# A change to a kernel

A Trainium2 kernel in Tile. Each change is traced through the code before it is run; then its result is given, and at the end why.

## The inputs

From the reference program:

~~~python
D_MODEL = 1024
BATCH = 1
SEQ = 256
DEPTH = 2
GRID_W = 64
CTX_LEN = 256
N_EVEN = (DEPTH + 1) // 2
N_ODD = DEPTH // 2
N_MOD = 6
EPS = 1e-6
NEG_BIG = -1e9
LB_MIN = 1e-30
HG_WIDTH = D_MODEL // 2
HG_HEAD_DIM = 128
HG_HEADS = HG_WIDTH // HG_HEAD_DIM
HG_CHUNK = 64
RG_WIDTH = D_MODEL - HG_WIDTH
RG_BLOCKS = 8
RG_BLOCK = RG_WIDTH // RG_BLOCKS
RG_CONV = 4
RG_C = 8.0
EVEN_SPLITS = (HG_WIDTH, HG_WIDTH, HG_WIDTH, HG_WIDTH, HG_WIDTH, RG_WIDTH, RG_WIDTH)
EVEN_IN = 5 * HG_WIDTH + 2 * RG_WIDTH
NA_HEADS = 16
NA_HEAD_DIM = D_MODEL // NA_HEADS
NA_KR = 8
NA_KC = 16
NA_QB = 16
NA_CB = NA_QB + NA_KC
D_FF = 2816
N_EXPERTS = 8
TOP_K = 2
D_FF_EXPERT = 2816
kernel_name = "hybrid_hgrn2_rglru_natten_moe_dit"
_drawn_inputs = setup_inputs
def setup_inputs(seed: int = 0) -> dict:
    key = jax.random.key(seed)
    keys = iter(jax.random.split(key, 40))
    f32 = jnp.float32
    D = D_MODEL
    def nrm(shape, scale):
        return jax.random.normal(next(keys), shape, f32) * scale
    def gain(shape):
        return 1.0 + nrm(shape, 0.1)
    a0 = jax.random.uniform(next(keys), (N_EVEN, 2, RG_WIDTH), f32, 0.9, 0.999)
    p0 = a0 ** (1.0 / RG_C)
    return {
        "x": nrm((BATCH, SEQ, D), 1.0),
        "c": nrm((BATCH, D), 1.0),
        "ctx": nrm((BATCH, CTX_LEN, D), 1.0),
        "c_ctx": nrm((D,), 1.0),
        "w_mod": nrm((DEPTH, D, N_MOD * D), 0.5 * D ** -0.5),
        "b_mod": nrm((DEPTH, N_MOD * D), 0.05),
        "norm_mix_g": gain((DEPTH, D)),
        "norm_ffn_g": gain((DEPTH, D)),
        "ev_w_in": nrm((N_EVEN, D, EVEN_IN), D ** -0.5),
        "ev_w_out": nrm((N_EVEN, D, D), D ** -0.5),
        "hg_lb_logits": nrm((N_EVEN, 2, HG_WIDTH), 1.0),
        "hg_onorm_g": gain((N_EVEN, HG_WIDTH)),
        "rg_conv_w": nrm((N_EVEN, RG_CONV, RG_WIDTH), RG_CONV ** -0.5),
        "rg_conv_b": nrm((N_EVEN, RG_WIDTH), 0.1),
        "rg_wa": nrm((N_EVEN, 2, RG_BLOCKS, RG_BLOCK, RG_BLOCK), RG_BLOCK ** -0.5),
        "rg_ba": nrm((N_EVEN, 2, RG_WIDTH), 0.1),
        "rg_wx": nrm((N_EVEN, 2, RG_BLOCKS, RG_BLOCK, RG_BLOCK), RG_BLOCK ** -0.5),
        "rg_bx": nrm((N_EVEN, 2, RG_WIDTH), 0.1),
        "rg_lambda": jnp.log(p0) - jnp.log1p(-p0),
        "na_w_qkv": nrm((N_ODD, D, 3 * D), D ** -0.5),
        "na_w_o": nrm((N_ODD, D, D), D ** -0.5),
        "na_q_g": gain((N_ODD, NA_HEAD_DIM)),
        "na_k_g": gain((N_ODD, NA_HEAD_DIM)),
        "na_rpb": nrm((N_ODD, NA_HEADS, 2 * NA_KR - 1, 2 * NA_KC - 1), 0.5),
        "ffn_w1": nrm((N_EVEN, D, D_FF), D ** -0.5),
        "ffn_w3": nrm((N_EVEN, D, D_FF), D ** -0.5),
        "ffn_w2": nrm((N_EVEN, D_FF, D), D_FF ** -0.5),
        "moe_router": nrm((N_ODD, D, N_EXPERTS), D ** -0.5),
        "moe_w1": nrm((N_ODD, N_EXPERTS, D, D_FF_EXPERT), D ** -0.5),
        "moe_w3": nrm((N_ODD, N_EXPERTS, D, D_FF_EXPERT), D ** -0.5),
        "moe_w2": nrm((N_ODD, N_EXPERTS, D_FF_EXPERT, D), D_FF_EXPERT ** -0.5),
    }
def setup_inputs(seed=0):
    import zlib
    import numpy as np
    out = dict(_drawn_inputs(seed))
    spreads = {}
    factors = {'hg_onorm_g': 3.46,
     'rg_ba': 4.349,
     'rg_bx': 3.129,
     'na_q_g': 7.579,
     'na_k_g': 8.0,
     'na_rpb': 4.793}
    for name, (base, spread) in spreads.items():
        noise = np.random.default_rng([zlib.crc32(name.encode()), seed]).standard_normal(out[name].shape)
        drawn = base * np.exp(spread * noise) if base else spread * noise
        out[name] = jnp.asarray(drawn.astype(out[name].dtype))
    for name, factor in factors.items():
        out[name] = (out[name] * factor).astype(out[name].dtype)
    return out
~~~

## The kernel

This version passes the check below. Parts that the changes do not touch are left out, as marked.

~~~python
from collections import deque
from contextlib import ExitStack, contextmanager
import numpy as np
import concourse.bass as bass
import concourse.tile as tile
from concourse import mybir
F32 = mybir.dt.float32
F32R = mybir.dt.float32r
I32 = mybir.dt.int32
U32 = mybir.dt.uint32
U8 = mybir.dt.uint8
AF = mybir.ActivationFunctionType
# ... lines 13 to 15 left out
D = 1024
KT = D // 128
NTOK = 512
NL = 256
# ... lines 20 to 22 left out
NE = 8
CAP = 96
EBLOCKS = [512, 512, 384]
RING = 4
NHI = 6
RING2 = 5
AHEAD = 150
# ... lines 30 to 35 stand in the diff
def _vec_layout():
    off = 0
    for name, n in (("c", 16), ("bm0", 48), ("bm1", 32), ("gm0", 8), ("gf0", 8), ("gm1", 8), ("lbl", 8), ("onorm", 4),
                    ("convw", 16), ("convb", 4), ("ba", 8), ("bx", 8), ("lam", 8), ("qg", 1), ("kg", 1),
                    ("invd", 1), ("invh", 1), ("eps", 1), ("sel", 2)):
# ... lines 41 to 44 left out
def sub(ap, off, dims):
    return bass.AP(tensor=ap.tensor, offset=ap.offset + off, ap=[ap.ap[0]] + [list(d) for d in dims])
def body(tc, A, out):
# ... lines 48 to 50 left out
    def sb(name, side="left"):
        return tc.tile_pool(name=name, bufs=1, side=side, reuse_waits="tile")
    const = ctx.enter_context(sb("const"))
    ring = ctx.enter_context(tc.tile_pool(name="ring", bufs=RING))
    wp = ctx.enter_context(tc.tile_pool(name="wp", bufs=NHI))
    banks = {}
    def psum_phase(**bufs):
        if "x" in banks:
            banks["x"].close()
        banks.clear()
        banks["x"] = x = ExitStack()
        banks["pool"] = x.enter_context(tc.tile_pool(name="ps", bufs=1, space=PSUM, reuse_waits="tile"))
        banks["bufs"] = bufs
    def ps(tag, n=512):
        t = banks["pool"].tile([128, 512], F32, name="ps_" + tag, tag=tag, bufs=banks["bufs"][tag])
        return t[:, :n] if n != 512 else t
    psum_phase(mm=4, hg=2, md=1, x=1)
    vec = const.tile([128, NVEC], F32, name="vec")
    sp.dma_start(vec, A["vec"])
    def V(name, a=0, n=None):
        o, m = _VEC[name]
        return vec[:, o + a:o + a + (m if n is None else n)]
    ident = const.tile([128, 128], F32, name="ident")
    sp.dma_start(ident, A["ident"])
    hT = A["hT"].rearrange("(k p) t -> p k t", p=128)
# ... lines 76 to 82 stand in the diff
    def chunk(src):
        turns.append(turns.pop(0))
        n, c = src.shape[1:]
        if turns[-1] is not wp:
            raw = turns[-1].tile([128, 2048], F32, name="raw", tag="raw")
            v = raw[:, :n * c].rearrange("p (n c) -> p n c", n=n)
# ... lines 89 to 91 left out
        for i, tag in ((0, "whi"), (n // 2, "wlo")):
            raw = wp.tile([128, 1024], F32, name=tag, tag=tag)[:, :n // 2 * c].rearrange("p (n c) -> p n c", c=c)
            sp.dma_start(raw, src[:, i:i + n // 2, :])
            v += [raw[:, k, :] for k in range(n // 2)]
        return v
    def halves(v):
        k, c = v.shape[1:]
        hi = wp.tile([128, 1024], F32R, name="whi", tag="whi")[:, :k * c].rearrange("p (k c) -> p k c", k=k)
        lo = wp.tile([128, 1024], F32R, name="wlo", tag="wlo")[:, :k * c].rearrange("p (k c) -> p k c", k=k)
        with tc.high_priority(offset=AHEAD if len(turns) == 1 else AHEAD2):
            latest[:] = act.copy(hi, v), dve.tensor_tensor(lo, v, hi.bitcast(F32), op=OP.subtract)
        return hi, lo
    latest = []
    @contextmanager
    def behind(*ops):
        with ExitStack() as x:
            for op in ops or latest:
                x.enter_context(tc.issue_after(op.ins))
            yield
    def weights(src, kt, cols, by):
        v = stream(src, kt, cols)
        if by == "k":
            return [halves(v[:, i * kt // 2:(i + 1) * kt // 2, :]) for i in range(2)]
        return [halves(v[:, :, i * cols // 2:(i + 1) * cols // 2]) for i in range(2)]
    def mm3(o, sh, sl, mh, ml, start, stop):
        pe.matmul(o, sh, mh, start=start, stop=False)
        pe.matmul(o, sh, ml, start=False, stop=False)
        pe.matmul(o, sl, mh, start=False, stop=stop)
    def split(hi, lo, src):
        return act.copy(hi, src), dve.tensor_tensor(lo, src, hi.bitcast(F32), op=OP.subtract)
    modp = ctx.enter_context(tc.tile_pool(name="modp", bufs=2))
    cond = const.tile([128, KT, 32], F32, name="cond")
    dve.memset(cond, 0.0)
    csig = cond[:, :, 0:2]
    cv = V("c").rearrange("p (k c) -> p k c", c=2)
# ... lines 127 to 137 stand in the diff
    def mod_finish():
        while pending:
            layer, blk, row = pending.pop()
            if by_feature(layer, blk):
                q = ps("x")
                for i in range(4):
                    pe.transpose(q[:, 128 * i:128 * i + 128], row[:, 128 * i:128 * i + 128], ident)
                m = modc[layer][:, 4 * blk:4 * blk + 4, :]
                dve.tensor_reduce(m, q.rearrange("p (a g b) -> p a b g", a=4, g=4)[:, :, 0:2, :], axis=AX.X, op=OP.add)
                dve.tensor_tensor(m, m, V("bm%d" % layer, 4 * blk, 4)[:, :, None].to_broadcast([128, 4, 2]), op=OP.add)
            else:
                p = ps("x")
                pe.matmul(p, selr, row[0], start=True, stop=False)
                pe.matmul(p, selr, row[1], start=False, stop=True)
                r = {2: gt1r, 4: GF, 5: gt2r}[blk // 2][:, 512 * (blk % 2):512 * (blk % 2) + 512]
# ... lines 153 to 171 stand in the diff
        if background and next(background[0], background) is background:
            background.pop(0)
    def finish():
        while background:
            step()
    def gain_cols(name, layer, which, gname):
        g = const.tile([128, KT, 2], F32, name=name)
        dve.scalar_tensor_tensor(g, modc[layer][:, 8 * which:8 * which + 8, :], 1.0,
                                 V(gname)[:, :, None].to_broadcast([128, KT, 2]), op0=OP.add, op1=OP.mult)
        return g
    def rstd_rows(acc, inv_n, n=4):
        cp = ps("hg", n)
        for j in range(n):
            pe.matmul(cp[:, j:j + 1], acc[:, 128 * j:128 * j + 128], inv_n, start=True, stop=True)
        r = rsqrt(cp, n, 1.0, modp)
        bp = ps("hg", 128 * n)
        for j in range(n):
            pe.matmul(bp[:, 128 * j:128 * j + 128], r[:, j:j + 1].to_broadcast([128, 128]), ident,
                      start=True, stop=True)
        return bp
    def rsqrt(x, n, scale, tp):
        v, y, b = (tp.tile([128, n], F32, name=f"rsq{i}", tag=f"rsq{i}_{n}", bufs=2) for i in range(3))
        dve.tensor_scalar(v, x, scale, EPS, op0=OP.mult, op1=OP.add)
        dve.tensor_scalar(y.bitcast(I32), v.bitcast(I32), -0.5, 1597463007.0, op0=OP.mult, op1=OP.add)
        for _ in range(3):
            dve.tensor_tensor(b, y, y, op=OP.mult)
            dve.scalar_tensor_tensor(b, b, -0.5, v, op0=OP.mult, op1=OP.mult)
# ... lines 199 to 207 stand in the diff
            else:
# ... lines 209 to 214 stand in the diff
        for k in ks:
            u = tp.tile([128, NL], F32, name="u", tag="u", bufs=4)
            shift = modc[layer][:, 8 * which_shift + k, 1 - s:2 - s]
            dve.scalar_tensor_tensor(u, h[:, k, c], G[:, k, 1 - s:2 - s], rstd, op0=OP.mult, op1=OP.mult)
            act.activation(uhi[:, k, c], u, AF.Identity, bias=shift)
            dve.scalar_tensor_tensor(ulo[:, k, c], u, shift, uhi[:, k, c].bitcast(F32), op0=OP.add, op1=OP.subtract)
    def norm_T(tp, *a):
        with tc.high_priority():
            for s in range(2):
                modulate(tp, a[0], stream_rstd(tp, a[0], s), s, range(KT), *a[1:])
    upx = ExitStack()
    up = upx.enter_context(sb("up"))
    Uhi = up.tile([128, KT, NTOK], F32R, name="Uhi", tag="Uhi")
    Ulo = up.tile([128, KT, NTOK], F32R, name="Ulo", tag="Ulo")
    w_in = A["w_in"]
    with sb("n0") as tp:
# ... lines 231 to 242 stand in the diff
            for k in range(4 * kk, 4 * kk + 4):
# ... lines 244 to 250 stand in the diff
            pp = [ps("mm"), ps("mm")]
            for n, s in ((NL, 0), (NL, 1)) if m == streams else ((NTOK, 0),):
                t = slice(n * s, n * s + n)
                for i, (hi, lo) in enumerate(w2):
                    for n_, k in enumerate(order):
                        mm3(pp[i][:, t], hi[:, k, :], lo[:, k, :], Uhi[:, k, t], Ulo[:, k, t], n_ == 0, n_ == KT - 1)
                    use(m + i, pp[i], t)
            step()
    def proj_N(w, col, tiles, use, n=2):
        for half in range(n):
            w2 = weights(w[:, col + 256 * half:col + 256 * half + 256], KT, 256, "k")
            for t in tiles:
                p = ps("mm", 256)
                tt = slice(128 * t, 128 * t + 128)
                for k in range(KT):
                    hi, lo = (x[:, k % 4, :] for x in w2[k // 4])
                    pe.matmul(p, Uhi[:, k, tt], hi, start=k == 0, stop=False)
                    pe.matmul(p, Uhi[:, k, tt], lo, start=False, stop=False)
                    pe.matmul(p, Ulo[:, k, tt], hi, start=False, stop=k == KT - 1)
                use(t, half, p)
# ... lines 271 to 277 left out
    with sb("mk", "right") as kp:
        xor = kp.tile([128, 128], F32, name="xor")
        ge = kp.tile([128, 8, 128], U8, name="ge")
        sp.dma_start(xor, A["xor"])
# ... lines 282 to 288 left out
    lam = V("lam")
# ... lines 290 to 307 left out
    RA = []
    def rglru(i, p):
        j = i % 2
        if j == 0:
            RA.append(rgp.tile([128, 2, 2, NTOK], F32, name="ra", tag="ra"))
        ra = RA[-1]
        bd = rgp.tile([128, 2, 2, 128], F32, name="bd", tag="bd")
        sp.dma_start(bd, A["rg_bd"][i])
        xp = rgp.tile([128, 2, 259], F32, name="xp", tag="xp")
        pool.memset(xp[:, :, 0:2], 0.0)
        pool.memset(xp[:, :, 258:259], 0.0)
        act.copy(xp[:, :, 2:258], p.rearrange("p (s t) -> p s t", s=2))
        xf = rgp.tile([128, NTOK], F32, name="xc", tag="xc", bufs=2)
        xc = xf.rearrange("p (s t) -> p s t", s=2)
        act.activation(xc, xp[:, :, 0:256], AF.Identity, bias=V("convb", i, 1), scale=V("convw", 4 * i, 1))
        for t in range(1, 4):
            dve.scalar_tensor_tensor(xc, xp[:, :, t:t + 256], V("convw", 4 * i + t, 1), xc, op0=OP.mult, op1=OP.add)
        for d in range(2):
            for g, (dst, bias) in enumerate(((ra, "ba"), (RI, "bx"))):
                q = ps("md")
                pe.matmul(q, bd[:, g, d, :], xf, start=True, stop=True)
                act.activation(dst[:, j, d, :], q, AF.Sigmoid, bias=V(bias, 4 * d + i, 1))
            dve.tensor_scalar(ra[:, j, d, :], ra[:, j, d, :], lsp[:, 4 * d + i:4 * d + i + 1], None, op0=OP.mult)
        dve.tensor_tensor(RI[:, j], RI[:, j], xf[:, None, :].to_broadcast([128, 2, NTOK]), op=OP.mult)
        if j == 0:
            return
        act.activation(RT, ra, AF.Tanh, scale=-1.0)
        act.activation(ra, ra, AF.Exp)
        dve.tensor_scalar(RT, RT, 0.0, None, op0=OP.max)
        for j in range(2):
            a2 = rgp.tile([128, 2, NTOK], F32, name="a2", tag="a2")
            act.activation(a2, ra[:, j], AF.Square)
            dve.scalar_tensor_tensor(RT[:, j], a2, 1.0, RT[:, j], op0=OP.add, op1=OP.mult)
        act.activation(RT, RT, AF.Sqrt)
        for j in range(2):
            r, gx, o = ra[:, j], RI[:, j], RG[:, i - 1 + j, :]
            dve.tensor_tensor(gx, gx, RT[:, j], op=OP.mult)
            dve.tensor_tensor_scan(o, r[:, 0, :], gx[:, 0, :], 0.0, op0=OP.mult, op1=OP.add)
            hb = rgp.tile([128, 2, NTOK], F32, name="a2", tag="a2")[:, 0, :]
            for s in range(2):
                e = [(-1, 256)]
                m = 256 * s + 255
# ... lines 350 to 362 stand in the diff
    SO = sop.tile([128, 4, NTOK], F32, name="SO")
    lbt = [const.tile([128, 8], F32, name=f"lbt{i}") for i in range(2)]
    dve.tensor_tensor(lbt[0], V("lbl"), V("lbl"), op=OP.subtract)
    act.activation(lbt[0], lbt[0], AF.Exp)
# ... lines 367 to 390 left out
    def take_v(t, half, p):
        act.copy(Vn[:, t, 256 * half:256 * half + 256], p)
    def hgrn(m):
        with tc.high_priority(offset=HG):
            hgrn_(m)
    def hgrn_(m):
# ... lines 397 to 407 left out
        act.copy(diag, p.rearrange("p (i t) -> p i t", i=4))
        T, n, l = F, NTOK, 1
        q0, k0 = Q[:, 0, :], K[:, 0, :]
        while l < 256:
            nb = NTOK // (2 * l)
            if l < 128:
                Km = hgp.tile([128, NTOK], F32, name="Km", tag="Km", bufs=2)
                act.copy(Km.rearrange("p (a b c) -> p a b c", b=2, c=l), sub(k0, 0, [(2 * l, nb), (NTOK + l, 2), (1, l)]))
# ... lines 416 to 484 left out
    acc = sop.tile([128, NTOK], F32, name="sqacc")
    with tc.high_priority():
# ... lines 487 to 493 left out
        rstd = rstd_rows(acc, V("invh"))
# ... lines 495 to 526 left out
    Uhi, Ulo = Mhi, Mlo
# ... lines 528 to 543 left out
    Uhi = up.tile([128, KT, NTOK], F32R, name="Uhi", tag="Uhi")
    Ulo = up.tile([128, KT, NTOK], F32R, name="Ulo", tag="Ulo")
# ... lines 546 to 548 left out
    held = []
    for f0, fn in FBLOCKS:
# ... lines 551 to 570 left out
        for c0 in range(0, D, D if last else 512):
            parts = []
            for nf, hh, hl, f0 in held:
                nc_ = 2048 // nf
# ... lines 575 to 581 left out
                    p = ps("mm")
# ... lines 583 to 591 left out
        held = []
# ... lines 593 to 596 left out
    Uhi = up.tile([128, KT, NTOK], F32R, name="Uhi", tag="Uhi")
    Ulo = up.tile([128, KT, NTOK], F32R, name="Ulo", tag="Ulo")
    norm_T(nrm, H, G3, 1, 0, Uhi, Ulo)
    background.append(mod((1, 8), (1, 9), (1, 10), (1, 11)))
    for _ in range(2):
        step()
    for t in range(2):
        for g in range(2):
            p = ps("md")
            for i in range(4):
                pe.transpose(p[:, 128 * i:128 * i + 128], H[:, 4 * g + i, 256 + 128 * t:384 + 128 * t], ident)
            act.copy(HN[:, t, 512 * g:512 * g + 512], p)
# ... lines 609 to 612 left out
    QT = atp.tile([128, KT, NL], F32, name="QT")
    qkx = ExitStack()
    qp = qkx.enter_context(sb("qkp"))
    def qk_part(col, tiles, done):
        nt, t0 = len(tiles), tiles[0]
        for c in range(0, D, 256):
            raw = qp.tile([128, nt, 256], F32, name="raw", tag="raw", bufs=3)
            ssq = qp.tile([128, nt, 4], F32, name="ssq", tag="ssq", bufs=2)
            def use(t, half, p):
                act.copy(raw[:, t - t0, :], p)
                sq = qp.tile([128, 256], F32, name="sqh", tag="sqh", bufs=2)
                act.activation(sq, p, AF.Square)
                dve.tensor_reduce(ssq[:, t - t0, :], sq.rearrange("p (h d) -> p h d", h=4), axis=AX.X, op=OP.add)
            proj_N(A["w_qkv"], col + c, tiles, use, 1)
            r = rsqrt(ssq.rearrange("p t h -> p (t h)"), 4 * nt, 1.0 / 64, qp)
            x = raw.rearrange("p t (h d) -> p (t h) d", h=4)
# ... lines 629 to 631 left out
            later.append((raw, nt, c // 128, done))
# ... lines 633 to 635 left out
    def turn_qk():
        raw, nt, k, done = later.pop(0)
        for t in range(0, nt, 2):
            p = ps("hg")
            for i in range(4):
                pe.transpose(p[:, 128 * i:128 * i + 128], raw[:, t + i % 2, 128 * (i // 2):128 * (i // 2) + 128], ident)
            done(t, k, p.rearrange("p (k t) -> p k t", k=2))
    def put_k(t, k, p):
        act.activation(kT[:, k:k + 2, 128 * t:128 * t + 256], p, AF.Copy, scale=V("kg"))
# ... lines 645 to 647 left out
    dve.tensor_scalar(qgs, V("qg"), 64 ** -0.5, None, op0=OP.mult)
    VN = atp.tile([128, 4, D], F32, name="VN")
    qk_part(D, range(4), put_k)
    qk_part(0, (2, 3), put_q)
    def put_v(t, half, p, c4):
        act.copy(VN[:, t, 512 * c4 + 256 * half:512 * c4 + 256 * half + 256], p)
    def v_part(c4):
        proj_N(A["w_qkv"], 2 * D + 512 * c4, range(4), lambda t, half, p: put_v(t, half, p, c4))
    v_part(0)
    turn_qk()
    qkx.close()
# ... lines 659 to 665 stand in the diff
        sp.dma_start(bias, A["bias"][2 * k:2 * k + 2, :, t].rearrange("h p c -> p h c"))
        S = [ps(tag), ps(tag)]
        for b, s in enumerate(S):
            r = slice(64 * b, 64 * b + 64)
            pe.matmul(s, QT[r, k, 128 * t:128 * t + 128], kT[r, k, :], start=True, stop=True)
        for b, s in enumerate(S):
            dve.tensor_tensor(s[:, 256:512], s[:, 256:512], bias[:, b], op=OP.add)
            st = smp.tile([128, 3], F32, name="st", tag="st", bufs=6)
            dve.tensor_reduce(st[:, 0:1], s, axis=AX.X, op=OP.max, negate=True)
            E[2 * k + b, t] = e = smp.tile([128, NTOK], F32, name="e", tag="e", bufs=EB)
# ... lines 676 to 678 left out
    finish()
    for g in range(2):
        c = slice(512 * g, 512 * g + 512)
        t = modp.tile([128, 512], F32, name="grow", tag="modrow")
        sp.dma_start(t, A["gf1"][:, c].to_broadcast([128, 512]))
# ... lines 684 to 688 left out
    wr = rowa.tile([128, KT, NE], F32, name="wr")
    sp.dma_start(wr, A["router"].rearrange("(k p) e -> p k e", p=128))
    X0 = mo.tile([128, KT, CAP], F32, name="X0")
# ... lines 692 to 698 left out
    dve.memset(ones, 1.0)
    ptx = ExitStack()
    ptp = ptx.enter_context(sb("ptp", "right"))
    aox = ExitStack()
    aop = aox.enter_context(sb("aop"))
# ... lines 704 to 733 stand in the diff
    dve.tensor_reduce(shs, shw.rearrange("p k e -> p e k"), axis=AX.X, op=OP.add)
    shl = const.tile([128, NE], F32, name="shl")
    p = ps("x", NE)
    pe.matmul(p, ones, shs, start=True, stop=True)
    dve.tensor_copy(shl, p)
# ... lines 739 to 745 stand in the diff
    UN = rt.tile([128, 2, D], F32, name="UN")
    sel = const.tile([128, 2, NE], F32, name="selr")
    mx = const.tile([128, 2, 8], F32, name="mx")
    oh = const.tile([128, 2, 2, NE], F32, name="oh")
    lg = rt.tile([128, 2, NE], F32, name="lg")
    prod = [ps("py", NE) for _ in range(2)]
    def logits(t, g):
# ... lines 753 to 756 left out
        act.copy(UT, p)
# ... lines 758 to 760 left out
    units = [(e, j) for e in range(NE) for j in range(len(EBLOCKS))]
    c0s = [0, 4, 8]
    def chunks():
        def up(e, j):
            for k in range(KT):
                yield A["moe_u%d" % j][e, k]
        yield from up(*units[0])
        for n, (e, j) in enumerate(units):
            if n + 1 < len(units):
                yield from up(*units[n + 1])
            for c in range(c0s[j], c0s[j] + EBLOCKS[j] // 128):
                yield A["moe_d"][e, c]
    coming, split_ahead, chores = chunks(), deque(), deque()
    def prefetch(n):
        while len(split_ahead) < n:
            c = next(coming, None)
            if c is None:
                break
            split_ahead.append(chunk(c))
    for g in range(2):
        wo = sum((weights(A["w_o"][512 * kk:512 * kk + 512, 512 * g:512 * g + 512], 4, 512, "k") for kk in range(2)), [])
        if g:
            prefetch(2)
        for t in range(2):
            p = ps("mm")
            tt = slice(128 * t, 128 * t + 128)
            for k in range(KT):
                hi, lo = (x[:, k % 2, :] for x in wo[k // 2])
                pe.matmul(p, Ahi[:, k, tt], hi, start=k == 0, stop=False)
                pe.matmul(p, Ahi[:, k, tt], lo, start=False, stop=False)
                pe.matmul(p, Alo[:, k, tt], hi, start=False, stop=k == KT - 1)
            c = slice(512 * g, 512 * g + 512)
            with tc.high_priority():
                tmp = modp.tile([128, 512], F32, name="tmp", tag="modrow")
# ... lines 795 to 801 left out
    UNh = mo2.tile([128, 2, D], F32R, name="UNh")
    UNl = mo2.tile([128, 2, D], F32R, name="UNl")
    DO = {}
    gate = mo2.tile([128, 2, NE], F32, name="gate")
    pos = mo2.tile([128, 2, NE], F32, name="pos")
    cnt = mo2.tile([128, NE + 1], I32, name="cnt")
    dop = ctx.enter_context(tc.tile_pool(name="dop", bufs=2, reuse_waits="tile"))
    ring2 = ctx.enter_context(tc.tile_pool(name="ring2", bufs=RING2, reuse_waits="tile"))
    turns += [ring] * (RING - 1) + [ring2] * RING2 + [wp] * NHI
    def place(t, e2):
        if t == 0:
            DO[e2] = dop.tile([128, 2, 2, CAP], F32R, name="DO", tag="DO")
        dve.tensor_tensor(DO[e2][:, t], iot[:, None, :CAP].to_broadcast([128, 2, CAP]),
                          pos[:, t, e2:e2 + 2, None].to_broadcast([128, 2, CAP]), op=OP.is_equal)
    def route(t):
        s = rt.tile([128, 1], F32, name="s1", tag="s1", bufs=2)
# ... lines 818 to 821 left out
        mf = rt.tile([128, 2], F32, name="mf", tag="mf", bufs=2)
        dve.max(mx[:, t, :], lg[:, t, :])
        dve.max_index(mi, mx[:, t, :], lg[:, t, :])
        dve.tensor_scalar(mf, mi[:, 0:2], 1.0, None, op0=OP.add)
# ... lines 826 to 832 stand in the diff
        dve.tensor_tensor(pos[:, t, :], p, sel[:, t, :], op=OP.mult)
        place(t, 0)
        return r
    placed = []
# ... lines 837 to 840 left out
    prefetch(LOOK)
# ... lines 842 to 845 left out
    X = {0: X0}
    def fill(e, k, v):
        placed[:] = [act.activation(X[e][:, k, :], v, AF.Identity, bias=shc[:, k:k + 1])]
    with tc.high_priority():
        first = [ps("py") for _ in range(2)]
        for t in range(2):
            for k in range(KT):
                pe.matmul(first[k // 4][:, CAP * (k % 4):CAP * (k % 4) + CAP], UN[:, t, 128 * k:128 * k + 128],
                          DO[0][:, t, 0, :].bitcast(F32), start=t == 0 and k % 4 == 0, stop=t == 1 and k % 4 == 3)
        for k in range(KT):
            fill(0, k, first[k // 4][:, CAP * (k % 4):CAP * (k % 4) + CAP])
    with behind(*placed):
        for t in range(2):
            split(UNh[:, t], UNl[:, t], UN[:, t])
    def gates():
# ... lines 861 to 869 left out
        p = ps("x", NE)
        for t in range(2):
            pe.matmul(p, ones, sel[:, t, :], start=t == 0, stop=t == 1)
        dve.tensor_copy(cnt[:, 0:NE], p)
        dve.tensor_reduce(cnt[:, NE:NE + 1], p, axis=AX.X, op=OP.max)
# ... lines 875 to 877 left out
    ex = ctx.enter_context(tc.tile_pool(name="ex", bufs=2, side="right", reuse_waits="tile"))
    HT, HIDDEN, PY = {}, {}, {}
    gt2x = ex.tile([128, 512], F32, name="gt2x", bufs=1)
    for b in range(2):
        r = slice(64 * b, 64 * b + 64)
        act.copy(gt2x[r, :], gt2r[r, 512 * b:512 * b + 512])
    def gather(e2):
        both = (e2, e2 + 1) if e2 else (1,)
        if e2:
            for t in range(2):
                place(t, e2)
                yield
        for e in both:
            X[e] = ex.tile([128, KT, CAP], F32, name="X", tag="X") if e % 3 else mo.tile([128, KT, CAP], F32, name="X0")
        for g in range(0, KT, 2):
            p = ps("x", 4 * CAP)
            for k in range(g, g + 2):
                v = p[:, 2 * CAP * (k - g):2 * CAP * (k - g) + 2 * CAP]
                for t in range(2):
                    for n, u in enumerate((UNh, UNl)):
                        pe.matmul(v, u[:, t, 128 * k:128 * k + 128], DO[e2][:, t].rearrange("p e c -> p (e c)"),
                                  start=k == g and t + n == 0, stop=k > g and t + n == 2)
            yield
            for k in range(g, g + 2):
                for e in both:
                    at = 2 * CAP * (k - g) + CAP * (e % 2)
                    fill(e, k, p[:, at:at + CAP])
            yield
    def chore():
        while chores:
# ... lines 908 to 930 stand in the diff
        act.activation(s[1][64:128, :fn], p[2][0:64, :], AF.Silu)
        dve.tensor_tensor(h[0][:, :fn], s[0][:, :fn], p[1], op=OP.mult)
        dve.tensor_tensor(h[1][0:64, :fn], s[1][64:128, :fn], p[2][64:128, :], op=OP.mult)
        HIDDEN[e, j] = h
    def turn(e, j):
        nc_ = EBLOCKS[j] // 128
        h = HIDDEN.pop((e, j))
# ... lines 938 to 944 stand in the diff
                pe.transpose(sub(p, at, [(CAP, 2), (1, 64)]), h[0][:, f], ident)
                pe.transpose(sub(p, at + 64, [(CAP, 2), (1, 32)]), h[1][0:64, f], ident[0:64, 0:64])
            (act.copy if c0 else dve.tensor_copy)(hT_[:, c0:c0 + n, :].rearrange("p c t -> p (c t)"), p)
        HT[e, j] = hT_
# ... lines 949 to 954 stand in the diff
            w = next_weights()
# ... lines 956 to 966 stand in the diff
            p = ps("x", NL)
            for t in range(2):
                n = 64 // (1 + i)
                o = DO[e - e % 2][:, t, e % 2, 64 * i:64 * i + n].bitcast(F32)
                for r in range(0, 128, n):
                    pe.matmul(p[r:r + n, 128 * t:128 * t + 128], o, ident, start=t == 0, stop=t == 1, tile_position=(0, r))
            act.copy(d, p)
            yield
        Y = []
        for b in range(3):
            y = modp.tile([128, 512], F32, name="y", tag="modrow")
            dve.tensor_tensor(y, PY[e][b], gt2r[:, 512 * b:512 * b + 512] if b < 2 else gt2x, op=OP.mult)
            Y.append([ex.tile([128, 512], F32R, name=n, tag=n, bufs=3) for n in ("Yh", "Yl")])
            split(*Y[b], y)
            yield
        for g in range(2):
            c = slice(512 * g, 512 * g + 512)
            r = slice(64 * g, 64 * g + 64)
            for t in range(2):
# ... lines 986 to 992 left out
                if e == NE - 1:
                    sp.dma_start(out[128 * t:128 * t + 128, c], HN[:, t, c])
                yield
    w13(0, 0)
    for n, (e, j) in enumerate(units):
        if j == 0 and (e == 0 or e % 2 and e + 1 < NE):
            chores.append(gather(e + e % 2))
# ... lines 1000 to 1002 left out
        if j == len(EBLOCKS) - 1:
            chores.append(scatter(e))
    for _ in chores.popleft():
        pass
    def overflow(e, at):
# ... lines 1008 to 1014 stand in the diff
        act.copy(T2, p)
        for k in range(KT):
            p = ps("x", 128)
            for i, u in enumerate((UNh, UNl)):
# ... lines 1019 to 1022 left out
        py = [ps("py"), ps("py")]
        for j, fn in enumerate(EBLOCKS):
            for a in range(2):
                pp = [ps("mm", fn) for _ in range(2)]
                for k in range(KT):
                    w = chunk(A["moe_u%d" % j][e, k])
                    for i in range(2):
                        pe.matmul(pp[i], X2[:, k, :], w[2 * i + a], start=k == 0, stop=k == KT - 1)
# ... lines 1031 to 1037 stand in the diff
                act.copy(hT2[:, :fn], p)
                for c in range(fn // 128):
                    w = chunk(A["moe_d"][e, c0s[j] + c])
                    for g in range(2):
                        pe.matmul(py[g], hT2[:, 128 * c:128 * c + 128], w[a][:, 512 * g:512 * g + 512],
                                  start=j + a + c == 0, stop=j == 2 and a == 1 and c == fn // 128 - 1)
        Y = [ex.tile([128, 512], F32, name="Y", tag="hN0", bufs=2) for _ in range(2)]
        for g in range(2):
            act.copy(Y[g], py[g])
        for t in range(2):
            for g in range(2):
# ... lines 1049 to 1051 left out
                tmp = modp.tile([128, 512], F32, name="tmp2", tag="modrow")
                dve.scalar_tensor_tensor(tmp, p, gate[:, t, e:e + 1], gt2r[:, c], op0=OP.mult, op1=OP.mult)
                dve.tensor_tensor(HN[:, t, c], HN[:, t, c], tmp, op=OP.add)
    most = nc.values_load(cnt[0:1, NE:NE + 1], min_val=0, max_val=NL)
    with tc.If(most > CAP):
        for e in range(NE):
            n = nc.values_load(cnt[0:1, e:e + 1], min_val=0, max_val=NL)
            for at in range(CAP, NL, 128):
                with tc.If(n > at):
# ... lines 1061 to 1065 left out
def bias_table(rpb):
    q, k = np.arange(NL)[:, None], np.arange(NL)[None, :]
# ... lines 1068 to 1070 left out
    return np.where(inside, t, np.float32(-1e9)).reshape(NA_HEADS, 2, 128, NL).transpose(0, 2, 1, 3)
def layout(I):
# ... lines 1073 to 1078 left out
    per = {
# ... lines 1080 to 1091 left out
        "invd": np.full((128, 1), 1.0 / D, f), "invh": np.full((128, 1), 1.0 / 512, f),
# ... lines 1093 to 1115 left out
    for j, fn in enumerate(EBLOCKS):
# ... lines 1117 to 1120 left out
def kernel(**inputs):
# ... lines 1122 to 1124 left out
    arrays, A = {}, {}
    for name, a in layout({k: np.asarray(v) for k, v in inputs.items()}).items():
        arrays[f"in_{name}"] = a
        A[name] = nc.dram_tensor(f"in_{name}", a.shape, mybir.dt.from_np(a.dtype), kind="ExternalInput").ap()
# ... lines 1129 to 1133 left out
~~~

## The check

Each version is built for the chip and then run in the instruction-level simulator with its race detector on. The run must end, and the outputs must be finite and agree with the reference within bounds. A version can fail by a data race, a semaphore race, a deadlock, NaN or inf, wrong values, a read of memory that it has not written, or a refusal by the build. The simulator fills memory that was never written with NaN and refuses most reads of bytes that still belong to an earlier tile. Tile gives a tile its slot at its first write; tiles of one tag take their slots in the order in which the code first writes them, while other ready work may be reordered; a deadlock over slots is found when the kernel is built. The race detector takes semaphore waits and drains, with what follows from them, as order. Queue order serves between TensorE's matmuls and transposes, except in the row-tile case below; on another engine it does not order a compute instruction's write after an earlier compute instruction's read, whatever the distance. It also counts as data races, when nothing orders them, two engines on one PSUM bank and 32-partition quadrant, reads included; two matmuls from different row tiles of one tiling mode into one bank and quadrant; and two Pool instructions in which different Q7 cores both read or both write the same 16 partitions, the cores being counted from each operand's start partition. A wait on an engine's compute instruction covers its earlier compute instructions. Most reads of SBUF or PSUM bytes last written under another tensor's name are refused, padding included.

## Change 1, to the kernel above

~~~diff
--- before.py
+++ after.py
@@ -30,6 +30,7 @@
 AHEAD2 = 50
 HG = 300
 LOOK = 12
+SLOTS = RING + RING2 + NHI - 1
 EPS = 1e-6
 FBLOCKS = [(0, 512), (512, 512), (1024, 512), (1536, 512), (2048, 512), (2560, 256)]
 _VEC = {}
@@ -76,7 +77,7 @@
     turns = [ring]
     def stream(src, kt, cols):
         turns.append(turns.pop(0))
-        raw = turns[-1].tile([128, 2048], F32, name="raw", tag="raw")
+        raw = turns[-1].tile([128, 2048], F32, name="raw", tag="raw", bufs=RING if len(turns) == 2 else None)
         v = raw[:, :kt * cols].rearrange("p (k c) -> p k c", k=kt)
         sp.dma_start(v, src.rearrange("(k p) c -> p k c", p=128))
         return v
@@ -127,11 +128,14 @@
     act.activation(csig, cv, AF.Sigmoid)
     dve.tensor_tensor(csig, csig, cv, op=OP.mult)
     modc = [const.tile([128, 48, 2], F32, name=f"modc{i}") for i in range(2)]
-    def mod_half(p, layer, blk, half):
-        w = stream(A["w_mod"][layer, 512 * half:512 * half + 512, 512 * blk:512 * blk + 512], 4, 512)
-        for j in range(4):
-            pe.matmul(p[32 * j:32 * j + 32, :], cond[:, 4 * half + j, :], w[:, j, :],
-                      start=half == 0, stop=half == 1, tile_position=(0, 32 * j))
+    def mod_load(layer, blk):
+        return [stream(A["w_mod"][layer, 512 * half:512 * half + 512, 512 * blk:512 * blk + 512], 4, 512)
+                for half in range(2)]
+    def mod_products(p, ww):
+        for half, w in enumerate(ww):
+            for j in range(4):
+                pe.matmul(p[32 * j:32 * j + 32, :], cond[:, 4 * half + j, :], w[:, j, :],
+                          start=half == 0, stop=half == 1, tile_position=(0, 32 * j))
     pending = []
     def by_feature(layer, blk):
         return layer == 0 or blk < 4 or blk in (6, 7)
@@ -153,19 +157,19 @@
                 dve.tensor_tensor(r, r, p, op=OP.add)
     def mod(*blks):
         for layer, blk in blks:
+            ww = mod_load(layer, blk)
+            yield
             p = ps("md" if "md" in banks["bufs"] else "mm")
-            for half in range(2):
-                mod_half(p, layer, blk, half)
-                if half:
-                    mod_finish()
-                    if by_feature(layer, blk):
-                        row = modp.tile([128, 512], F32, name="modrow", tag="modrow")
-                        act.copy(row, p)
-                    else:
-                        row = [modp.tile([128, 512], F32R, name="modrow", tag="modrow") for _ in range(2)]
-                        split(*row, p)
-                    pending.append((layer, blk, row))
-                yield
+            mod_products(p, ww)
+            mod_finish()
+            if by_feature(layer, blk):
+                row = modp.tile([128, 512], F32, name="modrow", tag="modrow")
+                act.copy(row, p)
+            else:
+                row = [modp.tile([128, 512], F32R, name="modrow", tag="modrow") for _ in range(2)]
+                split(*row, p)
+            pending.append((layer, blk, row))
+            yield
         mod_finish()
     background = []
     def step():
@@ -199,9 +203,8 @@
             latest_y[:] = [dve.scalar_tensor_tensor(y, b, 1.5, y, op0=OP.add, op1=OP.mult)]
         return y
     latest_y = []
-    def stream_rstd(tp, h, s):
+    def squares(tp, h, s, acc):
         c = slice(256 * s, 256 * s + 256)
-        acc = tp.tile([128, NL], F32, name="sqacc", tag="sqacc", bufs=2)
         for k in range(KT):
             if k == 0:
                 act.activation(acc, h[:, k, c], AF.Square)
@@ -209,6 +212,9 @@
                 sq = tp.tile([128, NL], F32, name="sq", tag="sq", bufs=2)
                 act.activation(sq, h[:, k, c], AF.Square)
                 dve.tensor_tensor(acc, acc, sq, op=OP.add)
+    def stream_rstd(tp, h, s):
+        acc = tp.tile([128, NL], F32, name="sqacc", tag="sqacc", bufs=2)
+        squares(tp, h, s, acc)
         return rstd_rows(acc, V("invd"), 2)
     def modulate(tp, h, rstd, s, ks, G, layer, which_shift, uhi, ulo):
         c = slice(256 * s, 256 * s + 256)
@@ -231,12 +237,28 @@
         H0 = tp.tile([128, KT, NTOK], F32, name="H0")
         for s in range(2):
             sp.dma_start(H0[:, :, NL * s:NL * s + NL], hT[:, :, NL * s:NL * s + NL])
-        rstd = [stream_rstd(tp, H0, s) for s in range(2)]
+        turns.append(tp)
+        early = {blk: mod_load(0, blk) for blk in (2, 0)}
+        acc = tp.tile([128, NTOK], F32, name="sqacc")
+        for s in range(2):
+            squares(tp, H0, s, acc[:, 256 * s:256 * s + 256])
         G = const.tile([128, KT, 2], F32, name="G0")
         first = []
+        def early_products(blk):
+            p = ps("md")
+            mod_products(p, early[blk])
+            mod_finish()
+            row = modp.tile([128, 512], F32, name="modrow", tag="modrow")
+            act.copy(row, p)
+            pending.append((0, blk, row))
         for kk in range(2):
-            background.append(mod((0, 2 + kk), (0, kk)))
-            finish()
+            early_products(2 + kk)
+            if kk == 0:
+                bp = rstd_rows(acc, V("invd"))
+                rstd = [bp[:, 256 * s:256 * s + 256] for s in range(2)]
+                wfirst = [stream(w_in[:, 2560 + 256 * m:2816 + 256 * m], KT, 256) for m in range(2)]
+            early_products(kk)
+            mod_finish()
             g = slice(4 * kk, 4 * kk + 4)
             dve.scalar_tensor_tensor(G[:, g], modc[0][:, 8 + 4 * kk:12 + 4 * kk, :], 1.0,
                                      V("gm0")[:, g, None].to_broadcast([128, 4, 2]), op0=OP.add, op1=OP.mult)
@@ -244,7 +266,13 @@
                 for s in range(2):
                     modulate(tp, H0, rstd[s], s, [k], G, 0, 0, Uhi, Ulo)
             if kk == 0:
-                first = sum((weights(w_in[:, 2560 + 256 * m:2816 + 256 * m], KT, 256, "c") for m in range(2)), [])
+                early.update((blk, mod_load(0, blk)) for blk in (3, 1))
+                first = [halves(v[:, :, 128 * i:128 * i + 128]) for v in wfirst for i in range(2)]
+                first = [(ps("mm"), hi, lo) for hi, lo in first]
+            for p, hi, lo in first if kk == 0 else ():
+                for k in range(4):
+                    mm3(p, hi[:, k, :], lo[:, k, :], Uhi[:, k, :], Ulo[:, k, :], k == 0, False)
+        turns[:] = [ring]
     def proj_T(w, col, ntile, use, order=range(KT), streams=None):
         for m in range(0, ntile, 2):
             w2 = weights(w[:, col + 128 * m:col + 128 * m + 256], KT, 256, "c")
@@ -350,13 +378,10 @@
                 dve.tensor_tensor_scan(sub(hb, m, e), sub(r[:, 1, :], m, e), sub(gx[:, 1, :], m, e),
                                        hb[:, 0:1] if s else 0.0, op0=OP.mult, op1=OP.add)
             dve.tensor_tensor(o, o, hb, op=OP.add)
-    pp = [ps("mm") for _ in range(4)]
-    for kk in range(2):
-        for i, (hi, lo) in enumerate(first):
-            for k in range(4 * kk, 4 * kk + 4):
-                mm3(pp[i], hi[:, k, :], lo[:, k, :], Uhi[:, k, :], Ulo[:, k, :], k == 0, k == KT - 1)
-            if kk:
-                rglru(i, pp[i])
+    for i, (p, hi, lo) in enumerate(first):
+        for k in range(4, KT):
+            mm3(p, hi[:, k, :], lo[:, k, :], Uhi[:, k, :], Ulo[:, k, :], False, k == KT - 1)
+        rglru(i, p)
     rgx.close()
     sox = ExitStack()
     sop = sox.enter_context(sb("sop", "right"))
@@ -659,7 +684,7 @@
     smx = ExitStack()
     smp = smx.enter_context(sb("smp", "right"))
     E, PT, O = {}, {}, {}
-    EB = 8
+    EB = 7
     def scores(n, tag="mm"):
         k, t = divmod(n, 2)
         bias = smp.tile([128, 2, NL], F32, name="bias", tag="bias", bufs=3)
@@ -704,30 +729,29 @@
     Ahi = aop.tile([128, KT, NL], F32R, name="Ahi")
     Alo = aop.tile([128, KT, NL], F32R, name="Alo")
     def transposes(h):
-        PT[h] = ptp.tile([128, 4, NL], F32, name="PT", tag="PT", bufs=2)
+        PT[h] = ptp.tile([128, 4, NL], F32, name="PT", tag="PT", bufs=3)
         for t in range(2):
             e = E.pop((h, t))
             p = ps("hg")
             for i in range(4):
                 pe.transpose(p[:, 128 * i:128 * i + 128], e[:, 128 * i:128 * i + 128], ident)
             act.copy(PT[h][:, :, 128 * t:128 * t + 128], p.rearrange("p (k t) -> p k t", k=4))
-    def values(h):
-        k, b = divmod(h, 2)
-        if b == 0:
-            O[k] = ps("md", NL)
-        pt = PT.pop(h)
+    def values(k):
+        o = ps("md", NL)
+        pt = [PT.pop(2 * k + b) for b in range(2)]
         for i in range(4):
-            pe.matmul(O[k][64 * b:64 * b + 64, :], VN[:, i, 64 * h:64 * h + 64], pt[:, i, :],
-                      start=i == 0, stop=i == 3, tile_position=(0, 64 * b))
-        if b == 1:
-            split(Ahi[:, k, :], Alo[:, k, :], O.pop(k))
+            for b in range(2):
+                h = 2 * k + b
+                pe.matmul(o[64 * b:64 * b + 64, :], VN[:, i, 64 * h:64 * h + 64], pt[b][:, i, :],
+                          start=i == 0, stop=i == 3, tile_position=(0, 64 * b))
+        split(Ahi[:, k, :], Alo[:, k, :], o)
     for h in range(NA_HEADS + 3):
         if 0 < h < NA_HEADS:
             scores(h)
         if 2 <= h <= NA_HEADS + 1:
             transposes(h - 2)
-        if h >= 3:
-            values(h - 3)
+        if h >= 4 and h % 2 == 0:
+            values(h // 2 - 2)
     shw = ptp.tile([128, KT, NE], F32, name="shw")
     dve.tensor_tensor(shw, wr, shc[:, :, None].to_broadcast([128, KT, NE]), op=OP.mult)
     shs = ptp.tile([128, NE], F32, name="shs")
@@ -739,7 +763,7 @@
     ptx.close()
     smx.close()
     atx.close()
-    psum_phase(mm=3, tr=1, py=3, x=1)
+    psum_phase(mm=3, py=3, x=2)
     rtx = ExitStack()
     rt = rtx.enter_context(sb("rt", "right"))
     hs = rt.tile([128, 2, 2], F32, name="hs")
@@ -826,7 +850,7 @@
         dve.tensor_tensor(oh[:, t], iot[:, None, 0:NE].to_broadcast([128, 2, NE]),
                           mf[:, :, None].to_broadcast([128, 2, NE]), op=OP.is_equal)
         dve.tensor_tensor(sel[:, t, :], oh[:, t, 0, :], oh[:, t, 1, :], op=OP.add)
-        p = ps("tr", NE)
+        p = ps("x", NE)
         if t:
             pe.matmul(p, ones, sel[:, 0, :], start=True, stop=False)
         pe.matmul(p, tri, sel[:, t, :], start=t == 0, stop=True)
@@ -908,23 +932,40 @@
             if next(chores[0], chores) is not chores:
                 return
             chores.popleft()
+    held = []
     def next_weights():
-        prefetch(LOOK + 1)
+        prefetch(SLOTS - len(held))
         chore()
-        return split_ahead.popleft()
+        held.append(split_ahead.popleft())
+        return held[-1]
+    counts = {}
+    @contextmanager
+    def third_group(e):
+        if e not in counts:
+            counts[e] = pe.value_load(cnt[0:1, e:e + 1], min_val=0, max_val=NL)
+        with tc.tile_critical(sync_engine=mybir.EngineType.PE, no_gpsimd_drain=True):
+            with pe.If(counts[e] > 64):
+                yield
+        held.clear()
     def w13(e, j, at_half=None):
         fn = EBLOCKS[j]
         p = [ps("mm", fn) for _ in range(3)]
         for k in range(KT):
             w = next_weights()
-            for b in range(3):
+            for b in range(2):
                 for q in range(4):
-                    a, n = (q // 2, q % 2) if b < 2 else (q % 2, q // 2)
-                    g, which = (n, b) if b < 2 else (2, n)
-                    pe.matmul(p[b][32 * q:32 * q + 32, :], X[e][:, k, 32 * g:32 * g + 32], w[2 * which + a],
+                    a, g = q // 2, q % 2
+                    pe.matmul(p[b][32 * q:32 * q + 32, :], X[e][:, k, 32 * g:32 * g + 32], w[2 * b + a],
                               start=k == 0, stop=k == KT - 1, tile_position=(0, 32 * q))
             if k == KT // 2 - 1 and at_half:
                 at_half()
+        dve.memset(p[2], 0.0)
+        ww = list(held)
+        with third_group(e):
+            for k in range(KT):
+                for q in range(4):
+                    pe.matmul(p[2][32 * q:32 * q + 32, :], X[e][:, k, 64:96], ww[k][q],
+                              start=k == 0, stop=k == KT - 1, tile_position=(0, 32 * q))
         s = [ex.tile([128, 512], F32, name="hs", tag="hs", bufs=2) for _ in range(2)]
         h = [ex.tile([128, 512], F32, name="hN%d" % i, tag="hN%d" % i, bufs=2) for i in range(2)]
         act.activation(s[0][:, :fn], p[0], AF.Silu)
@@ -938,7 +979,7 @@
         hT_ = ex.tile([128, 4, 2 * CAP], F32, name="hT", tag="hT", bufs=2)
         for c0 in range(0, nc_, 2):
             n = min(2, nc_ - c0)
-            p = ps("tr", 2 * CAP * n)
+            p = ps("x", 2 * CAP * n)
             for c in range(n):
                 f = slice(128 * (c0 + c), 128 * (c0 + c) + 128)
                 at = 2 * CAP * c
@@ -949,6 +990,7 @@
     def down(e, j):
         if j == 0:
             PY[e] = [ps("py") for _ in range(3)]
+            dve.memset(PY[e][2], 0.0)
         hT_ = HT.pop((e, j))
         nc_ = EBLOCKS[j] // 128
         for c in range(nc_):
@@ -956,11 +998,20 @@
             if (e, j) == units[-2] and c == 1:
                 turn(*units[-1])
             z, y = j == 0 and c == 0, j == len(EBLOCKS) - 1 and c == nc_ - 1
-            for b in range(3):
+            for b in range(2):
                 for q in range(4):
-                    a, g, col = (q // 2, q % 2, b) if b < 2 else (q % 2, 2, q // 2)
+                    a, g = q // 2, q % 2
                     pe.matmul(PY[e][b][32 * q:32 * q + 32, :], hT_[:, c, CAP * a + 32 * g:CAP * a + 32 * g + 32],
-                              w[a][:, 512 * col:512 * col + 512], start=z, stop=y, tile_position=(0, 32 * q))
+                              w[a][:, 512 * b:512 * b + 512], start=z, stop=y, tile_position=(0, 32 * q))
+        ww = list(held)
+        with third_group(e):
+            for c in range(nc_):
+                z, y = j == 0 and c == 0, j == len(EBLOCKS) - 1 and c == nc_ - 1
+                for q in range(4):
+                    a, col = q % 2, q // 2
+                    pe.matmul(PY[e][2][32 * q:32 * q + 32, :], hT_[:, c, CAP * a + 64:CAP * a + 96],
+                              ww[c][a][:, 512 * col:512 * col + 512], start=z, stop=y, tile_position=(0, 32 * q),
+                              skip_group_check=True)
     def scatter(e):
         DT = [ex.tile([128, NL], F32R, name="DT%d" % i, tag="DT%d" % i, bufs=1) for i in range(2)]
         for i, d in enumerate(DT):
@@ -1008,7 +1059,7 @@
         D2 = modp.tile([128, 2, 128], F32, name="D2", tag="modrow")
         T2 = ex.tile([128, NL], F32, name="T2", tag="DT0", bufs=1)
         X2 = ex.tile([128, KT, 128], F32, name="X2", tag="X")
-        p = ps("tr", NL)
+        p = ps("x", NL)
         for t in range(2):
             dve.tensor_scalar(D2[:, t, :], iot, float(at), pos[:, t, e:e + 1], op0=OP.add, op1=OP.is_equal)
             pe.transpose(p[:, 128 * t:128 * t + 128], D2[:, t, :], ident)
@@ -1031,7 +1082,7 @@
                 hN = modp.tile([128, 512], F32, name="hN", tag="modrow")
                 act.activation(hN[:, :fn], pp[0], AF.Silu)
                 dve.tensor_tensor(hN[:, :fn], hN[:, :fn], pp[1], op=OP.mult)
-                p = ps("tr", fn)
+                p = ps("x", fn)
                 for i in range(fn // 128):
                     pe.transpose(p[:, 128 * i:128 * i + 128], hN[:, 128 * i:128 * i + 128], ident)
                 hT2 = ex.tile([128, 512], F32, name="hT2", tag="hs", bufs=2)
~~~

### Trace

1. Hunks in order.
- `SLOTS = 4 + 5 + 6 - 1 = 14`.
- `stream`: tag `raw`, explicit `bufs` when `turns` has two entries.
- `mod_half` becomes `mod_load` and `mod_products`; `mod` loads one step before its products.
- `squares` is taken out of `stream_rstd`.
- The `n0` block: `turns.append(tp)`, `early`, a [128, 512] `sqacc`, `wfirst`, and four `mm` banks opened early.
- The `rglru` loop runs only k = 4..7.
- `EB` 8 to 7, `PT` bufs 2 to 3, `values` by head pair.
- PSUM phase `mm=3, py=3, x=2`; `tr` uses move to `x`.
- `next_weights` with `held`; `third_group` with a PE branch; `w13` and `down` split off their third group.

2. `stream` and `n0`. With `turns = [ring, tp]`, loads alternate. Blocks 2 and 0 take ring 1, tp 1, ring 2, tp 2; `wfirst` takes the third of each; block 3 the fourth; block 1 the fifth of each pool. The fifth needs the slot of `early[2]`, whose reader `early_products(2)` comes earlier in the code and needs nothing from block 1. This closes. Known space is ring 32 KiB, wp 48, up 32, n0 about 56 (raw 32, H0 16, small tiles 8) and `modp` a little over 4, far enough below 208 that the small const tiles do not matter.

3. `early_products`. The four column tiles write four quadrants of one `md` bank, each with `start=half == 0`. Clearing is per bank and quadrant, as the Trainium skill's PSUM page states, so tile j=1 does not clear tile j=0. `G` for kk reads `modc[0][:, 8 + 4 * kk:...]`, that is blocks 2 and 3; the shift reads blocks 0 and 1; `mod_finish` precedes both. Values hold.

4. `rstd_rows(acc, V("invd"))` with n=4 uses `hg` twice: `cp`, then `bp` of 512 columns, one bank. `rstd` slices stay in `bp` until the kk=1 modulation, and no printed `hg` use falls between. `scalar_tensor_tensor` has one PSUM input. Legal.

5. `first`: four `mm` tiles for `mm=4`, four `whi`/`wlo` pairs for `NHI = 6`. k=0..3 with `start` at k=0; k=4..7 later with `start` False and `stop` at 7. Each group owns its bank. Sound.

6. `mod` holds two ring slots across one yield. In `proj_T` one `stream` call falls between steps, so n, n+1 and n+2 fit in four. Other calls of `step` are partly left out, so nothing is concluded there.

7. Attention. Up to `scores(h)`, 2(h+1) `e` tiles exist and 2(h-2) have been transposed: 6 live, within `EB = 7`. At h=4 the live `PT` are 0, 1, 2: three slots. At h=18, `values(7)` pops 14 and 15. The column tiles at 0 and 64 write different quadrants. The space change is +4 KiB for `PT` and -2 KiB for `e`; the total cannot be formed.

8. PSUM phase: 3 + 3 + 2 = 8 banks. `gather` keeps an `x` tile over a yield while `turn` may take two. The second takes the slot of `turn`'s own first tile or that of the `gather` tile; `fill`, which frees the latter, needs only matmuls already issued and not `turn`. No cycle in this.

9. `third_group`. `cnt` is written in `gates`, whose call falls among lines left out. `dve.memset(p[2], 0.0)` makes DVE the first writer, so a skipped branch leaves readable zeros. Taken, `ww[k][q]` equals the former `w[2 * (q // 2) + q % 2]`. Rows from 64 up that are skipped meet zero selection when the count is at most 64. Values hold.

10. Weight slots. Before, chunk k was last read inside trip k of `w13`. Now `held.append(split_ahead.popleft())` followed by `ww = list(held)` means that all eight chunks of a `w13` are read again after trip 7. A slot is released only after its last reader. Question: do eight chunks always sit in distinct slots?

11. Steady state first. `turns` has ring 4, ring2 5, wp 6, a rotation of 15. `prefetch(SLOTS - len(held))` keeps held plus ahead at 14. Chunk n takes the place of chunk n-15, already past its readers. Steady state closes, provided the rotation began uniformly.

12. The start. During the `w_o` loop `turns[:] = [ring]` still holds, and `if g: prefetch(2)` puts c0 and c1 in `ring`. Only afterwards comes `turns += [ring] * (RING - 1) + [ring2] * RING2 + [wp] * NHI`, giving [ring, ring, ring, ring, ring2 x5, wp x6]. `prefetch(LOOK)` then makes c2..c11. `chunk` pops the front and uses it: c2 ring, c3 ring, c4 ring, c5 ring, c6..c10 ring2, c11 wp.

13. So `ring` receives six chunks, c0..c5, with `bufs=RING`, which is 4. c0..c3 fill it. The first write of c4 is its `sp.dma_start`, which must wait for a release among c0..c3, and c5 for another. Formerly trip k=0 of `w13(0, 0)` consumed c0 and freed it, so c4 came in time for trip 4.

14. Now `units[0]` is (0, 0) and its `up` yields c0..c7 for k = 0..7. The last readers of c0..c3 are the matmuls with `ww[0][q]` to `ww[3][q]` inside `third_group(0)`. That block also reads `ww[4]`, which is c4, and it is one unit under `tc.tile_critical`, so it cannot begin before c4 has landed. c4 waits for c0's slot; c0's slot waits for the critical block; the block waits for c4.

15. Can reordering or other slots break it? A chunk's pool is fixed by `turns[-1]` at the call, and c0..c3 are all live, so no free `ring` slot exists under any policy. Moving ready work ahead does not help, since the block itself needs c4, as does trip k=4. The `SLOTS` cap of 14 counts all pools together and does not see four places in one pool. No printed line between the `turns +=` and `prefetch(LOOK)` rotates `turns`; lines 837 to 840 are left out, and nothing printed suggests that they do.

16. `down` holds at most four chunks before its own block clears `held`; no further fault of this kind appears there. Without an earlier build refusal from unseen lines, the slot cycle of step 14 is met first, on every schedule, when the kernel is built. The forecast is a deadlock over the `ring` slots in the first `w13`.

Verdict before the run: it deadlocks (chance of passing: 6 in 100).

### Result

The version deadlocked.

~~~text
DeadlockException: Deadlock detected!
Tile raw_8031 (needed by I-8032, InstDMACopy from kernel.py::90) is waiting for a slot of tag 'raw' (without tag= or offset=, a tile's tag is its name) of pool 'ring' (bufs=4); all of that tag's slots are held by raw_7926, raw_7928, raw_8027, raw_8029.
Tile DO_10682 (needed by I-10683, InstTensorTensor from kernel.py::838) is waiting for a slot of tag 'DO' (without tag= or offset=, a tile's tag is its name) of pool 'dop' (bufs=2); all of that tag's slots are held by DO_8076, DO_9225.
Tile raw_8318 (needed by I-8319, InstDMACopy from kernel.py::90) is waiting for a slot of tag 'raw' (without tag= or offset=, a tile's tag is its name) of pool 'ring2' (bufs=5); all of that tag's slots are held by raw_8035, raw_8037, raw_8039, raw_8041, raw_8043.
Tile whi_8501 (needed by I-8502, InstDMACopy from kernel.py::95) is waiting for a slot of tag 'whi' (without tag= or offset=, a tile's tag is its name) of pool 'wp' (bufs=6); all of that tag's slots are held by whi_8045, whi_8167, whi_8171, whi_8298, whi_8302, whi_8306.
Tile wlo_8503 (needed by I-8504, InstDMACopy from kernel.py::95) is waiting for a slot of tag 'wlo' (without tag= or offset=, a tile's tag is its name) of pool 'wp' (bufs=6); all of that tag's slots are held by wlo_8047, wlo_8169, wlo_8173, wlo_8300, wlo_8304, wlo_8308.
Tile ps_mm_8295 (needed by I-8330, InstMatmult from kernel.py::958) is waiting for a slot of tag 'mm' of pool 'ps' (bufs=3); all of that tag's slots are held by ps_mm_8164, ps_mm_8165, ps_mm_8166.
If the tiles on a line above must be live at the same time, raise bufs= for their tag or give some of them another tag.
  line 1181, in kernel: with tile.TileContext(nc) as tc:
~~~

## Trying a fix

Step 14 already found this cycle, from the placement in steps 12 and 13: raw_8031 is c4, and the four `ring` slots are held by c0 and c1 (raw_7926, raw_7928) and c2 and c3 (raw_8027, raw_8029). The repair must count c0 and c1 in the rotation.

~~~diff
--- before.py
+++ after.py
@@ -832,5 +832,5 @@
     dop = ctx.enter_context(tc.tile_pool(name="dop", bufs=2, reuse_waits="tile"))
     ring2 = ctx.enter_context(tc.tile_pool(name="ring2", bufs=RING2, reuse_waits="tile"))
-    turns += [ring] * (RING - 1) + [ring2] * RING2 + [wp] * NHI
+    turns[:] = [ring] * (RING - 2) + [ring2] * RING2 + [wp] * NHI + [ring] * 2
     def place(t, e2):
         if t == 0:
~~~

Now c2 and c3 take `ring`, c4..c8 `ring2`, c9..c14 `wp`, and c15 and c16 reuse the places of c0 and c1. Every chunk n follows n-15, and at most 14 are held or ahead, so no critical block holds a slot its own chunks need. No pool grows. c9 and c10 now wait for slots that the `w_o` halves leave. The main risk is what the build deadlock hid: the PE branch, its semaphores and the skipped matmuls under the race detector. Chance of passing: 69 in 100.

The patched version passed the check.

The pass confirms that the rotation was the fault and that the PE branch, its semaphores and the skipped matmuls pass in the simulator for the counts that these inputs give; no run was made on a chip. The patch cures the fault for the check. It keeps the whole change. c9 and c10 now need `wp` slots which the `w_o` halves free, and c15 and c16, in place of c4 and c5, now wait for the slots of c0 and c1. That no left-out line rotates `turns` was assumed. Hunks were not tested singly.

## Why change 1 failed

The rule that decides the case is that a slot is freed only after the last access to its tile, here its last reader, and the slot lines of the message agree with it. Before the change, every read of a chunk lay inside its own trip of `w13`, so c0 was free before trip 4 needed c4. The uneven start of the rotation was already there and did no harm.

On a chip. The build stops while the instructions are being ordered, so no program exists and nothing reaches a chip.

The trace in hindsight. Steps 12 to 14 decided the case, and they hold. Step 15 rested partly on the left-out lines 837 to 840; the message settles that doubt for the failing version, since c4 is refused a `ring` slot. Step 11's condition that the rotation begin uniformly is what the patched version supplies. Step 6 left some calls of `step` open and step 7 formed no total; the patched version passed with those hunks kept. No second fault showed.

To carry over. When a change moves the last read of several streamed tiles behind a later block that reads them all, count the tiles per pool from the first allocation, including any prefetched before the rotation list is set. A cap on the total over all pools does not bound one pool.
